# A change to a kernel

A Trainium2 kernel in Tile. Each change is traced through the code before it is run; then its result is given, and at the end why.

## The inputs

From the reference program:

~~~python
D_MODEL = 1024
BATCH = 1
SEQ = 512
DEPTH = 2
N_MIXERS = 2
N_HEADS = 16
HEAD_DIM = D_MODEL // N_HEADS
Q_BLOCK = 128
SSM_GROUP = 16
N_GROUPS = D_MODEL // SSM_GROUP
STATE = 64
D_FF = ((8 * D_MODEL // 3 + 127) // 128) * 128
CONV_W = 3
N_ATTN = (DEPTH + 1) // 2
N_SSM = DEPTH // 2
EPS = 1e-6
DT_MIN = 1e-3
DT_MAX = 1e-1
kernel_name = "hybrid_stickbreak_s5_convffn_adaln"
_drawn_inputs = setup_inputs
def setup_inputs(seed: int = 0) -> dict:
    key = jax.random.key(seed)
    ks = iter(jax.random.split(key, 40))
    nrm = lambda shape, std: jax.random.normal(next(ks), shape, jnp.float32) * std
    D, G, P, H, F = D_MODEL, N_GROUPS, STATE, SSM_GROUP, D_FF
    n_idx = jnp.arange(P, dtype=jnp.float32)
    inp = {}
    inp["x"] = nrm((BATCH, SEQ, D), 1.0)
    inp["c"] = nrm((BATCH, D), 1.0)
    inp["norm_mix"] = 1.0 + nrm((DEPTH, D), 0.02)
    inp["norm_ffn"] = 1.0 + nrm((DEPTH, D), 0.02)
    inp["w_mod"] = nrm((DEPTH, D, 6 * D), 0.5 * D ** -0.5)
    inp["b_mod"] = nrm((DEPTH, 6 * D), 0.02)
    inp["w_qkv"] = nrm((N_ATTN, D, 3 * D), D ** -0.5)
    inp["w_o_attn"] = nrm((N_ATTN, D, D), D ** -0.5)
    inp["w_in_ssm"] = nrm((N_SSM, D, D), D ** -0.5)
    inp["a_re"] = -0.5 + nrm((N_SSM, G, P), 0.01)
    inp["a_im"] = math.pi * n_idx + nrm((N_SSM, G, P), 0.01)
    inp["log_dt"] = jax.random.uniform(next(ks), (N_SSM, G), jnp.float32,
                                       math.log(DT_MIN), math.log(DT_MAX))
    inp["b_re"] = nrm((N_SSM, G, P, H), (2 * H) ** -0.5)
    inp["b_im"] = nrm((N_SSM, G, P, H), (2 * H) ** -0.5)
    inp["c_re"] = nrm((N_SSM, G, H, P), (2 * P) ** -0.5 * 4.0)
    inp["c_im"] = nrm((N_SSM, G, H, P), (2 * P) ** -0.5 * 4.0)
    inp["d_skip"] = nrm((N_SSM, D), 1.0)
    inp["w_glu"] = nrm((N_SSM, D, D), D ** -0.5)
    inp["b_glu"] = nrm((N_SSM, D), 0.02)
    inp["w_o_ssm"] = nrm((N_SSM, D, D), D ** -0.5)
    inp["w_up"] = nrm((DEPTH, D, 2 * F), D ** -0.5)
    inp["conv_w"] = nrm((DEPTH, CONV_W, 2 * F), CONV_W ** -0.5)
    inp["conv_b"] = nrm((DEPTH, 2 * F), 0.02)
    inp["w_down"] = nrm((DEPTH, F, D), F ** -0.5)
    inp["norm_out"] = 1.0 + nrm((D,), 0.02)
    inp["w_fin"] = nrm((D, 2 * D), 0.5 * D ** -0.5)
    inp["b_fin"] = nrm((2 * D,), 0.02)
    return inp
def setup_inputs(seed=0):
    import zlib
    import numpy as np
    out = dict(_drawn_inputs(seed))
    spreads = {}
    factors = {'norm_mix': 8.0,
     'norm_ffn': 7.087,
     'a_re': 64.0,
     'b_im': 2.688,
     'c_im': 2.677,
     'b_glu': 64.0,
     'conv_b': 7.45,
     'norm_out': 8.333,
     'b_re': 2.978,
     'c_re': 2.949,
     'b_fin': 2.902}
    for name, (base, spread) in spreads.items():
        noise = np.random.default_rng([zlib.crc32(name.encode()), seed]).standard_normal(out[name].shape)
        drawn = base * np.exp(spread * noise) if base else spread * noise
        out[name] = __import__('jax').numpy.asarray(drawn.astype(out[name].dtype))
    for name, factor in factors.items():
        out[name] = (out[name] * factor).astype(out[name].dtype)
    return out
~~~

## The kernel

This version passes the check below. Parts that the changes do not touch are left out, as marked.

~~~python
import math
from contextlib import ExitStack, contextmanager
from itertools import count
import concourse.bass as bass
import concourse.tile as tile
from concourse import mybir
F32 = mybir.dt.float32
F32R = mybir.dt.float32r
BF16 = mybir.dt.bfloat16
I32 = mybir.dt.int32
AF = mybir.ActivationFunctionType
ALU = mybir.AluOpType
PSUM = bass.MemoryType.PSUM
DRAM = bass.MemoryType.DRAM
P = 128
T = 512
D = 1024
KD = D // P
F = 2816
NF = F // P
NH = 16
HD = 64
NG = 64
NPAIR = NG // 2
GROUPS = (8, 8, 6)
CH = 8
NC = T // CH
EPS = 1e-6
NW = 5
STATK = 0
STATN = 2
HEADK = 6
HEADS = (1, 2)
HEADW = (4, 8, 11, 13, 13)
UPRE = 12
NACC = 6
NIDLE = (5, 2, 0, 9, 0)
USTG = (6, 7)
BGU = 2
PACE = 6.0
NHOLD = 2
APIN = 7
FILL = (7, 8, 13, 16)
FILL0 = (8, 10, 12, 14)
FILL7 = (6, 9, 12, 15)
TST = (0, 2, 3)
FINK = 5
FINV = 1
FINA = 8
FINS = 8
FINT = 1
FINL = 1
FORD = (0, 1, 2, 3, 4, 5, 6, 7)
FINC = 512
NGLU = 5
NU = 4
NPRE = 3
KPRE = 5
NWT = 6
TAIL = 3
QK = 'kq'
BGA = 3
ZM = ((1, 0), (1, 1), (3, 0), (3, 1))
TAUX = 7
CACT = (0, 4)
_COLS = [("c0", KD), ("norm_mix", 2 * KD), ("norm_ffn", 2 * KD), ("b_mod", 96), ("norm_out", KD),
         ("b_fin", 16), ("b_glu", KD), ("conv_w", 2 * 3 * 2 * NF), ("conv_b", 2 * 2 * NF),
         ("d_skip", KD), ("log_dt", NPAIR), ("a_re", NPAIR), ("a_im", NPAIR)]
_OFF = {}
# ... lines 70 to 73 left out
NSMALL = _n
NMOD = _OFF["conv_w"]
OUT_SHAPE = (2, D * T // 2)
def trunk(tc, I, out, tap=lambda *a: None):
    with ExitStack() as ctx:
        _trunk(ctx, tc, I, out, tap)
def _trunk(ctx, tc, I, out, tap):
    nc = tc.nc
    V, S, G, PE, SP = nc.vector, nc.scalar, nc.gpsimd, nc.tensor, nc.sync
    def pool(name, bufs=1, **kw):
        return ctx.enter_context(tc.tile_pool(name=name, bufs=bufs, **kw))
# ... lines 85 to 92 left out
    def pe_pin(ins):
        tc.keep_in_program_order(ins)
    def bank(p=None, name="ps"):
        p = p or mm
        return p.tile([P, 512], F32, tag="b", name=name)
    x = [xp.tile([P, T], F32, tag=f"x{k}", name=f"x{k}") for k in range(KD)]
    small = cp.tile([P, NSMALL], F32, tag="small", name="small")
    consts = cp.tile([P, 272], F32, tag="consts", name="consts")
    gctx = ExitStack()
    gvp = gctx.enter_context(tc.tile_pool(name="gemv", bufs=1, side="right"))
    cact = gvp.tile([P, D], F32, tag="cact", name="cact")
    crow = wp.tile([P, D], F32, tag="wraw", bufs=3, name="crow")[0:1, :]
    SP.dma_start(crow, I["c"])
    crows = wp.tile([P, D], F32, tag="wraw", bufs=3, name="crows")
# ... lines 107 to 111 left out
    ones = cp.tile([P, P], F32, tag="ones", name="ones")
    V.memset(ones, 1.0)
    V.memset(crows, 0.0)
    epst = cp.tile([P, 1], F32, tag="epst", name="epst")
    V.memset(epst, EPS)
    maskb = cp.tile([P, T], BF16, tag="maskb", name="maskb")
    def sm(name, i=0, n=KD):
        o = _OFF[name] + i
        return small[:, o:o + n]
    pin = {"head": []}
    line = {}
    def follow(eng, fn):
        with tc.issue_after(line[eng].ins) if eng in line else ExitStack():
            line[eng] = fn()
        return line[eng]
    def load_w(src, n=D, name="w", own=None, lined=False):
        raw = wp.tile([P, D], F32, tag="wraw", bufs=3, name=name + "_r")
        if isinstance(own, list):
            pin["load"] = SP.dma_start(raw, src)
            cols = slice(0, D // 2), slice(D // 2, D)
            for q, cs in enumerate(cols):
                pe_pin(S.activation(own[q], raw[:, cs], AF.Copy))
            for q, cs in enumerate(cols):
                pe_pin(V.tensor_tensor(own[2 + q], raw[:, cs], own[q].bitcast(F32), ALU.subtract))
            return own[:2], own[2:]
        if own:
            wh, wl = (own.tile([P, D], F32R, tag=name + g, name=name + g) for g in ("_h", "_l"))
        else:
            wh = wp.tile([P, D], F32R, tag="wH", bufs=NW, name=name + "_h")
            wl = wp.tile([P, D], F32R, tag="wL", bufs=NW, name=name + "_l")
        pin["load"] = SP.dma_start(raw[:, :n], src)
        order = follow if lined else lambda eng, fn: fn()
        order("S", lambda: S.activation(wh[:, :n], raw[:, :n], AF.Copy))
        pin["split"] = order("V", lambda: V.tensor_tensor(wl[:, :n], raw[:, :n], wh[:, :n].bitcast(F32), ALU.subtract))
        return wh, wl
    def mm3(ps, lhs, rhs, start, stop, pinned=False):
        (ah, al), (bh, bl) = lhs, rhs
        ins = PE.matmul(ps, ah, bh, start=start, stop=False)
        if pinned:
            tc.keep_in_program_order(ins)
        PE.matmul(ps, ah, bl, start=False, stop=False)
        PE.matmul(ps, al, bh, start=False, stop=stop)
    def head_w(srcs, nm):
        hx = ExitStack()
        own = hx.enter_context(tc.tile_pool(name=f"hw{nm}", bufs=1, side="right", reuse_waits="tile"))
        return hx, [load_w(src, name=f"{nm}{q}", own=own if q < 2 else None) for q, src in enumerate(srcs)]
    def wk(w, k):
        if isinstance(w[0], list):
            return tuple(half[k // 4][:, k % 4 * P:(k % 4 + 1) * P] for half in w)
        return w[0][:, k * P:(k + 1) * P], w[1][:, k * P:(k + 1) * P]
    raw = cp.tile([P, 112], F32, tag="modraw", name="modraw")
    mod = cp.tile([P, 112], F32, tag="mod", name="mod")
    G.memset(raw, 0.0)
    def gemv_step(col, pinned=True, w=None, load=True, lined=False, queue=SP, hold=ExitStack):
        if w is None:
            third = pin.get("third")
            if third and next(third[1]) % 3 == 2:
                w = third[0].tile([P, D], F32, tag="wg3", bufs=1, name=f"wg{col}")
            else:
                w = gvp.tile([P, D], F32, tag="wg", bufs=2, name=f"wg{col}")
# ... lines 172 to 178 left out
    def gemv_fin(col, n=KD):
        b = sm("b_mod", col, n) if col < 96 else sm("b_fin", col - 96, n)
        V.tensor_tensor(mod[:, col:col + n], raw[:, col:col + n], b, ALU.add)
    def mcol(l, v, j):
        return l * 48 + v * 8 + j
    bgq = []
    for l, v in [(0, 2), (0, 3), (0, 4), (0, 5)] + [(1, v) for v in range(6)] + [(2, 0), (2, 1)]:
        for j in range(KD):
            bgq.append((mcol(l, v, j), None))
        bgq.append((None, mcol(l, v, 0)))
    def bg(n, pinned=True, lined=False, queue=SP, hold=ExitStack):
        while n > 0 and bgq:
            c, f = bgq.pop(0)
            if c is None:
                gemv_fin(f)
            else:
                gemv_step(c, pinned, lined=lined, queue=queue, hold=hold)
                n -= 1
        if bgq and bgq[0][0] is None:
            gemv_fin(bgq.pop(0)[1])
    def scale_of(name, l, base):
        a = cp.tile([P, KD], F32, tag=f"A{name}{l}", name=f"A{name}{l}")
        V.scalar_tensor_tensor(a, mod[:, base:base + KD], 1.0, sm(name, l * KD), ALU.add, ALU.mult)
        return a
    HALF = (slice(0, T // 2), slice(T // 2, T))
    FULL = slice(0, T)
    def new_acc():
        return np_.tile([P, T], F32, tag="acc", bufs=1, name="acc")
    def acc_sq(acc, k, cr=FULL):
        if k == 0:
            S.activation(acc[:, cr], x[0][:, cr], AF.Square)
        else:
            sq = np_.tile([P, T], F32, tag="sq", bufs=2, name="sq")
            S.activation(sq[:, cr], x[k][:, cr], AF.Square)
            V.tensor_tensor(acc[:, cr], acc[:, cr], sq[:, cr], ALU.add)
    def rstd_new(acc):
        dg = np_.tile([P, T], F32, tag="dg", bufs=1, name="dg")
        return dict(acc=acc, ps=bank(aux, "stat"), dg=dg, bc=dg)
    def sqrt_table():
        warm = np_.tile([P, 64], F32, tag="warm", bufs=1, name="warm")[:, 0:1]
        tc.keep_in_program_order(S.activation(warm, ones[:, 0:1], AF.Abs_reciprocal_sqrt))
    def rstd_y(R, cr, pinned=False, more=(), between=lambda: None, ahead=False):
# ... lines 221 to 230 left out
        v, y, t = (np_.tile([P, 4 * w], F32, tag=g, bufs=2, name=g)[:, :t1 - t0] for g, w in (("nv", 1), ("ny", 4), ("ntm", 1)))
# ... lines 232 to 237 left out
    def rstd_stat(R, cr, pinned=False):
        ps, y = R["ps"][:, cr], R["dg"][:, cr]
        ins = PE.matmul(ps, ones, R["acc"][:, cr], start=True, stop=True)
        if pinned:
            pe_pin(ins)
        t = np_.tile([P, T], F32, tag="sq", bufs=2, name="ntw")[:, :cr.stop - cr.start]
        S.activation(y, ps, AF.Abs_reciprocal_sqrt, bias=epst, scale=1.0 / D)
        V.scalar_tensor_tensor(t, y, -0.5 / D, y, ALU.mult, ALU.mult)
        V.scalar_tensor_tensor(t, ps, D * EPS, t, ALU.add, ALU.mult)
        R["y"] = V.scalar_tensor_tensor(y, t, 1.5, y, ALU.add, ALU.mult)
    def new_h():
        hh = [hp_.tile([P, T], F32R, tag=f"hH{k}", name=f"hH{k}") for k in range(KD)]
        hl = [hp_.tile([P, T], F32R, tag=f"hL{k}", name=f"hL{k}") for k in range(KD)]
        return hh, hl
    def half_cols(ap, cr):
        return ap.rearrange("p (j c) -> p j c", j=CH)[:, :, cr.start // CH:cr.stop // CH]
    def norm_tile(h, k, bc, a, b, cr=FULL, pinned=False, first=None, mid=None):
        n = cr.stop - cr.start
        t = np_.tile([P, T], F32, tag="nt1", bufs=2, name="nt1")[:, :n]
        u = np_.tile([P, T], F32, tag="nt2", bufs=1, name="nt2")[:, :n]
# ... lines 258 to 270 left out
        if mid:
            mid()
        dve = V.tensor_tensor(hl, u, hf, ALU.subtract)
        keep(dve)
        pin["head"].append([act, aff, dve])
    def head_mm(R, h, a, b, hd):
# ... lines 277 to 279 left out
        for n, (k, cr) in enumerate(todo):
# ... lines 281 to 283 left out
            for q, (w, ps) in enumerate(hd):
# ... lines 285 to 288 left out
                else:
                    for half in range(2):
                        pe_pin(PE.matmul(ps[:, cr], wk(w, k)[half], h[0][k][:, cr], start=not half, stop=False))
            if not n:
                for w, ps in hd:
                    pe_pin(PE.matmul(ps[:, cr], wk(w, k)[0], h[1][k][:, cr], start=False, stop=False))
    @contextmanager
    def behind_head(pins=None):
        with ExitStack() as st:
            for ins in pin["head"][-1] if pins is None else pins:
                st.enter_context(tc.issue_after(ins.ins))
            yield
    def resid(mt, ps, gate, cr, acc2, perm, lined=False):
        xs, pv = x[mt][:, cr], ps[:, cr]
        if perm:
            xs = xs.rearrange("p (c j) -> p j c", j=CH)
            pv = half_cols(ps, cr)
        add = lambda: V.scalar_tensor_tensor(xs, pv, gate, xs, ALU.mult, ALU.add)
        follow("V", add) if lined else add()
        if acc2 is not None:
            acc_sq(acc2, mt, cr)
    def out_proj(wsrc, rhs, gcol, acc2, nm, tail=TAIL, perm=False, n=D, after=lambda: None, part=(), last=None, head=None, getw=None, step=lambda: None, early={}):
        nk = len(rhs)
        whole = KD - (tail if acc2 is not None else 0)
        lined = getw is not None
        getw = getw or (lambda mt: early[mt] if mt in early else load_w(wsrc(mt), n=n, name=f"{nm}{mt}"))
        def cols(ap, cr):
            return half_cols(ap, cr) if perm and cr != FULL else ap[:, cr]
        def run(ps, w, cr, mid={}, k0=0, pinned=False):
            for k in range(k0, nk):
                if k in mid:
                    mid[k]()
                mm3(cols(ps, cr), wk(w, k), (cols(rhs[k][0], cr), cols(rhs[k][1], cr)), k == 0, k == nk - 1, k in mid or pinned)
        def gate(mt):
            return mod[:, gcol + mt:gcol + mt + 1]
        part = list(part)
        if not part:
            for mt in range(NHOLD):
                w, ps = getw(mt), bank(name=f"{nm}{mt}")
                for k in range(nk - 1):
                    mm3(ps, wk(w, k), rhs[k], k == 0, False, True)
                part.append((w, ps, nk - 1))
        for mt in range(whole):
# ... lines 332 to 345 left out
        R = rstd_new(acc2)
# ... lines 347 to 350 left out
        for q, (mt, w, ps) in enumerate(ws):
            mid = {}
            if q == 1:
                mid[STATK if nk > 6 or last else STATN] = lambda: rstd_stat(R, ca, True)
            run(ps, w, cb, mid, pinned=True)
            if last and mt == KD - 1:
# ... lines 357 to 361 left out
    def up_src(l, i, s):
        r = (l * 2 * NF + 2 * i + s) * P
        return I["w_up"][r:r + P, :]
    def ffn(l, R, prep=None, last=None, hook=lambda: None):
# ... lines 366 to 369 left out
        with ExitStack() as fc:
            fp = fc.enter_context(tc.tile_pool(name=f"ffn{l}", bufs=1, reuse_waits="tile"))
            todo = []
            i0 = 0
            for gi, gn in enumerate(GROUPS):
                todo += [(up_src(l, i, s), D, f"up{l}_{i}_{s}") for i in range(max(i0, 2), i0 + gn) for s in range(2)]
                todo += [(I["w_down"][(l * KD + mt) * P:(l * KD + mt + 1) * P, i0 * P:(i0 + gn) * P], gn * P, f"dn{l}_{gi}_{mt}") for mt in range(KD)]
                i0 += gn
            made = []
            def split_next(lined=True):
                if todo:
                    src, n, nm = todo.pop(0)
                    made.append(load_w(src, n=n, name=nm, lined=lined))
            def take():
                if not made:
                    split_next(False)
                return made.pop(0)
            def conv(i, s, ps):
                mt = s * NF + i
                ca = fp.tile([P, T], F32, tag=f"ca{s}", bufs=2, name=f"ca{s}")
                cw = _OFF["conv_w"] + l * 3 * 2 * NF + mt
                cb = _OFF["conv_b"] + l * 2 * NF + mt
                tapw = [small[:, cw + q * 2 * NF:cw + q * 2 * NF + 1] for q in range(3)]
                follow("S", lambda: S.activation(ca, ps, AF.Identity, bias=small[:, cb:cb + 1], scale=tapw[2]))
                for q in (1, 2):
                    follow("V", lambda: V.scalar_tensor_tensor(ca[:, q:], ps[:, :T - q], tapw[2 - q], ca[:, q:], ALU.mult, ALU.add))
                return ca
            def unit_out(i, j, pss, nxt=lambda: None):
                cg = conv(i, 0, pss[0])
                nxt()
                m = bank(aux if i < 2 else mm, "gm") if prep else fp.tile([P, T], F32, tag="gm", bufs=1, name="gm")
                ga = m if prep else cg
                follow("S", lambda: S.activation(ga, cg, AF.Silu))
                cv = conv(i, 1, pss[1])
                follow("V", lambda: V.tensor_tensor(m, ga, cv, ALU.mult))
                nxt()
                gh = fp.tile([P, T], F32R, tag=f"gH{j}", name=f"gH{i}")
                gl = fp.tile([P, T], F32R, tag=f"gL{j}", name=f"gL{i}")
                follow("S", lambda: S.activation(gh, m, AF.Copy))
                follow("V", lambda: V.tensor_tensor(gl, m, gh.bitcast(F32), ALU.subtract))
                return gh, gl
            i0 = 0
            step = None
            credit = [0.0]
            def pace(us):
                credit[0] += us
                while credit[0] >= PACE:
                    credit[0] -= PACE
                    step()
            line.clear()
            for gi, gn in enumerate(GROUPS):
                gs = []
                i = i0
                if gi == 2:
                    hook()
                if gi == 0:
                    hx, ws = pin["hw"]
                    hd = [(q, s, ws[2 * q + s], bank(name=f"up{l}_{q}_{s}")) for q in range(2) for s in range(2)]
                    head_mm(R, h, a, b, [q[2:] for q in hd])
                    hx.close()
                    for q in range(len(HEADW)):
                        with behind_head(pin["head"][HEADW[q]]):
                            split_next(q > 2)
                    if not l:
                        bg(2, False, hold=behind_head)
                    pin["prep"] = [pin["split"]]
                    for q in range(2):
# ... lines 437 to 439 left out
                for i in range(i, i0 + gn):
# ... lines 441 to 447 left out
                    def nxt():
                        if not skip or not skip.pop():
                            split_next()
                    gs.append(unit_out(i, i - i0, av, nxt))
                    if l or (4, 0, 0)[gi] <= i - i0 < (8, 0, 6)[gi]:
                        bg(BGU if l else 1, lined=True)
                    pace(11.0)
                def after():
                    if l == 0 and gi < 2:
                        bg(1, lined=True)
                    pace(5.4)
                head = None
                if gi == 2 and prep:
                    while step():
                        pass
                    head = [I["w_in"][bi * P:(bi + 1) * P, :] for bi in range(4)], "win"
                R2 = out_proj(lambda mt: I["w_down"][(l * KD + mt) * P:(l * KD + mt + 1) * P, i0 * P:(i0 + gn) * P], gs, mcol(l, 5, 0),
                         acc2 if gi == 2 else None, f"dn{l}_{gi}_", tail=TAIL + (FINT if last else 0), n=gn * P, after=after, last=last if gi == 2 else None, head=head,
                         getw=lambda mt: take(), step=split_next)
                i0 += gn
            while step():
                pass
        return R2
    def attention(acc, sq7):
        with ExitStack() as av_, ExitStack() as ac:
            vp = av_.enter_context(tc.tile_pool(name="attnv", bufs=1, reuse_waits="tile"))
            otile = lambda i, nm: vp.tile([P, T], F32, tag=f"o{i}", name=nm)
            wgs = vp.tile([P, 4, D], F32, tag="vn", name="wgs")
            def wload(v, k):
                c = mcol(0, v, k)
                pe_pin(SP.dma_start(wgs[:, (2 * k + 1 - v) % 4, :], I["w_modT"][c * P:(c + 1) * P, :]))
# ... lines 479 to 482 left out
            a = cp.tile([P, KD], F32, tag="Amix0", name="Amix0")
            def loads(k):
                for v in (1, 0):
                    wload(v, k)
                raw = wp.tile([P, D], F32, tag="wraw", bufs=3, name=f"wv{k}_r")
                pin["load"] = SP.dma_start(raw, I["w_v"][k * P:(k + 1) * P, :])
                pe_pin(pin["load"])
                return raw
            def high(k):
                w = [wp.tile([P, D], F32R, tag=f"w{g.upper()}", bufs=NW, name=f"wv{k}_{g}") for g in "hl"]
                pe_pin(S.activation(w[0], raws[k], AF.Copy))
                return w
            def gv_mul(v, k):
                gemv_step(mcol(0, v, k), True, wgs[:, (2 * k + 1 - v) % 4, :], False)
            def gv(v, k):
                gv_mul(v, k)
                gv_act(v, k)
            def gv_act(v, k):
                c = mcol(0, v, k)
                pe_pin(S.activation(mod[:, c:c + 1], raw[:, c:c + 1], AF.Identity, bias=sm("b_mod", c, 1)))
                if v:
                    gain(k)
            def gain(k):
                wn = sm("norm_mix", k, 1)
                pe_pin(S.activation(a[:, k:k + 1], mod[:, mcol(0, 1, k):mcol(0, 1, k) + 1], AF.Identity, bias=wn, scale=wn))
            def prods(k, w):
                for i in vo:
                    nb, tt = divmod(i, 4)
                    mm3(vb[i], (h[0][k][:, tt * P:(tt + 1) * P], h[1][k][:, tt * P:(tt + 1) * P]),
                        (w[0][:, nb * 512:(nb + 1) * 512], w[1][:, nb * 512:(nb + 1) * 512]), k == 0, k == KD - 1, k == 0)
            R = rstd_new(acc)
            R["bc"] = {0: bank(aux, "rbc"), T // 2: bank(name="rbc")}
            rb = np_.tile([P, T], F32, tag="sq", bufs=2, name="rb")
            raw0 = wp.tile([P, D], F32, tag="wraw", bufs=3, name="wv0_r")
# ... lines 517 to 519 left out
            wv0 = [wp.tile([P, D], F32R, tag=f"w{g.upper()}", bufs=NW, name=f"wv0_{g}") for g in "hl"]
# ... lines 521 to 526 left out
            def dg(cr):
                for i in range(cr.start // P, cr.stop // P):
                    dst = R["dg"][:, i * P:(i + 1) * P]
                    if cr.start:
                        G.tensor_scalar(dst, ident, y[:, i:i + 1], 0.0, ALU.mult, ALU.add)
                    else:
                        pe_pin(S.activation(dst, ident, AF.Copy, scale=y[:, i:i + 1]))
            def rbc(cr):
                pe_pin(PE.matmul(R["bc"][cr.start][:, cr], ones, R["dg"][:, cr], start=True, stop=True))
            def high0(q):
                cs = slice(q * 512, (q + 1) * 512)
                pe_pin(S.activation(wv0[0][:, cs], raw0[:, cs], AF.Copy))
            def low0(q):
                cs = slice(q * 512, (q + 1) * 512)
                pe_pin(V.tensor_tensor(wv0[1][:, cs], raw0[:, cs], wv0[0][:, cs].bitcast(F32), ALU.subtract))
            h = new_h()
            nt = np_.tile([P, T], F32, tag="nt1", bufs=2, name="nt1_0")
            af = np_.tile([P, T], F32, tag="nt2", bufs=1, name="nt2_0")
            def norm0(cr):
                pe_pin(V.tensor_tensor(nt[:, cr], x[0][:, cr], R["bc"][cr.start][:, cr], ALU.mult))
            def affine0(cr):
                for dst in (h[0][0], af):
                    pe_pin(S.activation(dst[:, cr], nt[:, cr], AF.Identity, bias=mod[:, 0:1], scale=a[:, 0:1]))
            def rest0(cr):
                pe_pin(V.tensor_tensor(h[1][0][:, cr], af[:, cr], h[0][0][:, cr].bitcast(F32), ALU.subtract))
            ca, cb = HALF
            vo = (0, 1, 4, 5, 2, 3, 6, 7)
# ... lines 554 to 556 left out
            def prod0(tiles, terms):
                for i in tiles:
                    nb, tt = divmod(i, 4)
                    for p_, q in terms:
                        pe_pin(PE.matmul(vb[i], h[p_][0][:, tt * P:(tt + 1) * P], wv0[q][:, nb * 512:(nb + 1) * 512], start=p_ == 0 and q == 0, stop=False))
            HI, LO = ((0, 0), (0, 1)), ((1, 0),)
            dg(ca)
# ... lines 564 to 590 left out
            for k in range(1, KD):
                def mid():
                    nxt[0] = high(k + 1) if k < KD - 1 else None
                    pe_pin(V.tensor_tensor(w[1], raws[k], w[0].bitcast(F32), ALU.subtract))
                    if k < KD - 1:
                        gv(1, k + 1)
# ... lines 597 to 606 left out
            vn = vp.tile([P, 4, D], F32, tag="vn", name="vn")
# ... lines 608 to 615 left out
            warm = np_.tile([P, 64], F32, tag="warm", bufs=1, name="warm")[:, 0:1]
            pe_pin(S.activation(warm, ones[:, 0:1], AF.Sigmoid))
            ap = ac.enter_context(tc.tile_pool(name="attn", bufs=1, reuse_waits="tile"))
            pin["third"] = ap, count()
            kz = [[ap.tile([P, T], F32R, tag=f"kz{b}{h2}", name=f"kz{b}{h2}") for h2 in range(2)] for b in range(2)]
            for b in range(2):
                for h2 in range(2):
                    G.memset(kz[b][h2][(1 - h2) * HD:(2 - h2) * HD].bitcast(F32), 0.0)
            with behind_head([last_load]):
                SP.dma_start(sV[0:1, :].rearrange("o (a b) -> (o a) b", a=16), kz[0][0][HD:HD + 16, :D // 16].bitcast(F32))
            vs = [otile(i, f"vs{i}") for i in range(8)]
# ... lines 627 to 632 left out
            def v_diff(i, order):
                nb, tt = divmod(i, 4)
                dst = vn[:, tt, nb * 512:(nb + 1) * 512]
                order("V", lambda: V.tensor_tensor(dst, dst, vs[i], ALU.subtract))
            scale = HD ** -0.5
            oT = [None] * 8
# ... lines 639 to 641 left out
            qkw = {}
            def qk_load(pr, nm, lined=False):
                s = "qk".index(nm)
                qkw[pr, nm] = load_w(I["w_qk"][(2 * pr + s) * P:(2 * pr + s + 1) * P, :], name=f"w{nm}{pr}", lined=lined)
            def proj(pr, todo=None):
# ... lines 647 to 649 left out
                def unit(s, w, ps, k):
                    mm3(ps, wk(w, k), (h[0][k], h[1][k]), k == 0, k == KD - 1, pr > 0)
                    if k == KD - 1:
                        if todo is None:
                            evict(s, ps)
                        else:
                            todo.append(lambda: evict(s, ps))
                def evict(s, ps):
                    lo, hi = slice(0, HD), slice(HD, P)
                    if s:
                        kl = kz[pr % 2]
                        st = [ap.tile([P, T], F32R, tag=g, bufs=2, name=f"{g}{pr}") for g in ("kA", "kB")]
                    else:
                        st = [np_.tile([P, T], F32, tag=g, bufs=2, name=f"q_{g}{pr}").bitcast(F32R) for g in ("sq", "nt1")]
# ... lines 664 to 668 left out
                    for h2, (t, own, other) in enumerate(heads):
                        order("V", lambda: V.tensor_tensor(kl[h2][own] if s else t[other], ps[own], t[own].bitcast(F32), ALU.subtract))
                    r[s] = st + kl if s else st
                for nm in QK:
# ... lines 673 to 675 left out
            def z_row(pr, i, order=free):
# ... lines 677 to 688 left out
                for h2 in range(2):
                    om = ap.tile([P, n], F32, tag=f"om{i}", bufs=2, name="om")
# ... lines 691 to 694 left out
            def t_grp(pr, gi, order=free):
                js = ((0,), (1,), (2, 3))[gi]
                for h2 in range(2):
                    pt = bank(aux if pr >= TAUX else mm, name=f"t{pr}_{h2}_{gi}")
                    c = 0
                    for j in js:
                        for i in range(j, 4):
                            pe_pin(PE.transpose(pt[:, c:c + P], wts[pr][h2][i][:, j * P:(j + 1) * P], ident))
                            c += P
                    t = ap.tile([P, T], F32, tag="wT", bufs=NWT, name="wT")
                    order("S", lambda: S.activation(t[:, :c], pt[:, :c], AF.Identity, bias=ones[:, 0:1], scale=-1.0))
                    wT[pr, h2, gi] = t
# ... lines 707 to 746 left out
            def wsrc(mt):
                return I["w_oa"][mt * P:(mt + 1) * P, :]
# ... lines 749 to 752 left out
                def run(a, b):
                    for u in units[a:b]:
                        u()
# ... lines 756 to 800 left out
            def o_tiles(k):
                oh[k], ol[k] = (hp_.tile([P, T], F32R, tag=f"h{g}{k}", name=f"o{g}{k}") for g in "HL")
            def o_split(k, order=follow):
                o_tiles(k)
                order("S", lambda: S.activation(oh[k], oT[k], AF.Copy))
                order("V", lambda: V.tensor_tensor(ol[k], oT[k], oh[k].bitcast(F32), ALU.subtract))
            def out_w(mt):
                part.append([load_w(wsrc(mt), name=f"wo{mt}", lined=True), None])
            def out_w2():
                out_w(1)
                out_w(2)
# ... lines 812 to 814 left out
            def wo_unit(mt, k):
                if not k:
                    part[mt][1] = bank(name=f"wo{mt}")
                if oh[k] is None:
                    o_split(k)
                mm3(part[mt][1], wk(part[mt][0], k), (oh[k], ol[k]), k == 0, False, APIN < 8)
            def wo_units(ks, mts):
                return [lambda mt=mt, k=k: wo_unit(mt, k) for k in ks for mt in mts]
# ... lines 823 to 827 left out
            def half_w(mt, tags):
                early[mt] = load_w(wsrc(mt), name=f"wo{mt}", own=[otile(q, f"wo{mt}_{i}").bitcast(F32R) for i, q in enumerate(tags)])
# ... lines 830 to 832 left out
            R = out_proj(wsrc, list(zip(oh, ol)), mcol(0, 2, 0), acc2, "wo", part=[(w, ps, 7) for w, ps in part], early=early,
                         head=([up_src(0, q, s) for q in range(2) for s in range(2)], "upo"))
        return R
    sB = dram.tile([8, P, 2, 512], F32, tag="sB", name="sB")
    sC = dram.tile([8, P, 8, P], F32, tag="sC", name="sC")
    sT = dram.tile([8, P, 8, P], F32, tag="sT", name="sT")
    sR = dram.tile([8, P, 2, 256], F32, tag="sR", name="sR")
    sL = dram.tile([2, 8, NPAIR * P], F32, tag="sL", name="sL")
    decay = cp.tile([P, NPAIR], F32, tag="decay", name="decay")
    def ssm_prep(fc):
        pp = fc.enter_context(tc.tile_pool(name="prep", bufs=1, reuse_waits="tile"))
        E = G
        def cmul(orr, oi, ar, ai, br, bi, t1, t2, e=E):
            e.tensor_tensor(t1, ar, br, ALU.mult)
            e.tensor_tensor(t2, ai, bi, ALU.mult)
            e.tensor_tensor(orr, t1, t2, ALU.subtract)
            e.tensor_tensor(t1, ar, bi, ALU.mult)
            e.tensor_tensor(t2, ai, br, ALU.mult)
            e.tensor_tensor(oi, t1, t2, ALU.add)
        def bcast(ap, n):
            return ap.rearrange("p (q o) -> p q o", o=1).to_broadcast([P, ap.shape[1], n])
        def gen():
            pw = pp.tile([P, 2, 9, NPAIR], F32, tag="pw", name="pw")
            npi = pp.tile([P, 9, NPAIR], F32, tag="npi", name="npi")
            fr, fi = (pp.tile([P, NPAIR], F32, tag=g, name=g) for g in ("fr", "fi"))
            tc1 = ExitStack()
            pt_ = tc1.enter_context(tc.tile_pool(name="prept", bufs=1, reuse_waits="tile"))
            def v32(tag, n=NPAIR, dt=F32):
                return pt_.tile([P, n], dt, tag=tag, name=tag)
            def expo(dst, src):
                xx, k, r, p = (v32(f"e{q}") for q in range(4))
                ki = v32("eki", dt=I32)
                MAGIC = 12582912.0
# ... lines 866 to 885 left out
            NA = 9
            an, k, co, si = (pt_.tile([P, NA, NPAIR], F32, tag=g, name=g) for g in ("an", "sk", "co", "si"))
            for q in range(NA):
                V.tensor_scalar(an[:, q, :], ph, float(1 << q), None, ALU.mult)
            MAGIC = 12582912.0
# ... lines 891 to 907 left out
            tmp, tmp2 = (pt_.tile([P, 3, NPAIR], F32, tag=g, name=g) for g in ("c1", "c2"))
# ... lines 909 to 929 left out
            lf = pt_.tile([P, 2, 8, NPAIR], F32, tag="lf", name="lf")
            lt1, lt2 = (pt_.tile([P, 8, NPAIR], F32, tag=g, name=g) for g in ("lt1", "lt2"))
# ... lines 932 to 935 left out
            def lf_out():
                pt = bank(aux, "ptl")
                for m in range(4):
                    pe_pin(PE.transpose(pt[:, m * P:(m + 1) * P], lf[:, m // 2, m % 2 * 4:m % 2 * 4 + 4, :].rearrange("p a q -> p (a q)"), ident))
                lt = pt_.tile([P, 4, P], F32, tag="lt", name="lt")
                S.activation(lt.rearrange("p m n -> p (m n)"), pt, AF.Copy)
                SP.dma_start(sL.rearrange("r (s a) (q n) -> (a q) (r s) n", s=2, n=P), lt)
            HP = NPAIR // 2
            for hb in range(2):
                ps_ = slice(hb * HP, (hb + 1) * HP)
                tb = pt_.tile([P, 2, HP, NC], F32, tag="tb", name="tb")
                tt = pt_.tile([P, 2, HP, 32], F32, tag="tt", name="tt")
# ... lines 948 to 962 left out
            pb = tc2.enter_context(tc.tile_pool(name="prepb", bufs=1, reuse_waits="tile"))
            kza = pb.tile([P, 2, 112 + P], F32, tag="kz", name="kz")
            bda = pb.tile([P, 2, 2, 4, 32], F32, tag="bd", name="bd")
            E.memset(kza[:, :, :112], 0.0)
            E.memset(bda, 0.0)
            t1 = pb.tile([P, 4 * 144], F32, tag="t1", name="t1")
            t2 = pb.tile([P, 4 * 144], F32, tag="t2", name="t2")
            bb = pb.tile([P, 2, NPAIR, 16], F32, tag="bb", name="bb")
            ball = pb.tile([P, 2, NPAIR, 16], F32, tag="bl", name="ball")
            for ri in range(2):
                G.dma_start(ball[:, ri].rearrange("p a b -> p (a b)"), I[("b_re", "b_im")[ri]])
            def v3(t):
                return t[:, :512].rearrange("p (q o) -> p q o", o=16)
# ... lines 976 to 979 left out
            def direct(bi, bd, cl):
                pk = bank(aux, f"pk{bi}")
                for ri in range(2):
                    for q in range(4):
                        pe_pin(PE.matmul(pk[q * 32:(q + 1) * 32, :P], bd[:, ri, q, :], cl[:, ri, q, 0:8, :].rearrange("p a h -> p (a h)"), start=ri == 0, stop=ri == 1))
                kz = kza[:, bi % 2, :]
                S.activation(kz[:, 112:], pk[:, :P], AF.Copy)
                V.scalar_tensor_tensor(kz[:, 112:128], delta, sm("d_skip", bi, 1), kz[:, 112:128], ALU.mult, ALU.add)
            def t_out(bi, js):
                kz = kza[:, bi % 2, :]
                for j in js:
                    held(sT[bi].rearrange("(h j) g c -> j g h c", j=8)[j], kz[:, 112 - 16 * j:240 - 16 * j])
            def held(out, in_):
                tc.keep_in_program_order(SP.dma_start(out, in_))
            def load_bl(bi):
                put = held if bi else G.dma_start
                lam = pb.tile([P, 2, 512], F32, tag="lam", name="lam")
                bt = pb.tile([P, 2, 512], F32, tag="bt", name="bt")
                cs = slice(bi * 512, (bi + 1) * 512)
                for ri in range(2):
                    put(lam[:, ri, :], sL[ri, :, cs].rearrange("(o j) x -> o j x", o=1).to_broadcast([16, 8, 512]))
                    put(bt[:, ri, :], I[("b_reT", "b_imT")[ri]][:, cs].rearrange("h (o x) -> h o x", o=1).to_broadcast([16, 8, 512]))
                return lam, bt
            def cl_out(bi, cl):
                for ri in range(2):
                    for g2 in range(2):
                        held(sC[bi, ri * 64:ri * 64 + 64].rearrange("n (q g) c -> g n q c", g=2)[g2],
                             cl[g2 * 64:g2 * 64 + 64, ri, :, 1:, :].rearrange("n q a h -> n q (a h)"))
            owe = None
            nxt = load_bl(0)
            for bi in range(8):
                qs = slice(bi * 4, bi * 4 + 4)
                bl = pb.tile([P, 2, 512], F32, tag="bl", name="bl")
# ... lines 1013 to 1018 left out
                bc = pb.tile([P, 2, 4, 16], F32, tag="bc", name="bc")
# ... lines 1020 to 1022 left out
                cl = pb.tile([P, 2, 4, 9, 16], F32, tag="cl", name="cl")
                def v4(t):
                    return t[:, :4 * 144].rearrange("p (q a h) -> p q a h", q=4, a=9)
                def cpv(ap):
                    v = ap[:, :, qs].rearrange("p a q -> p q a")
                    return v.rearrange("p q (a o) -> p q a o", o=1).to_broadcast([P, 4, 9, 16])
                def cv(ri):
                    return bc[:, ri].rearrange("p q (o h) -> p q o h", o=1).to_broadcast([P, 4, 9, 16])
# ... lines 1031 to 1034 left out
                E.tensor_tensor(v4(t2), cv(1), cpv(pw[:, 0]), ALU.mult)
                E.tensor_tensor(cl[:, 1], v4(t1), v4(t2), ALU.subtract)
                bd = bda[:, bi % 2]
                for g2 in range(2):
# ... lines 1039 to 1055 left out
        def step():
            try:
                with behind_head(), behind_head(pin["prep"]):
                    next(g)
                return True
            except StopIteration:
                return False
        return step
    sU = dram.tile([8, CH, P, NC], F32, tag="sU", name="sU")
    sV = dram.tile([T + 1, D], F32, tag="sV", name="sV")
    def ssm(R):
# ... lines 1067 to 1069 left out
        with ExitStack() as zc:
            zp = zc.enter_context(tc.tile_pool(name="ssz", bufs=1, reuse_waits="tile"))
            zf = [zp.tile([P, T], F32, tag=f"z{k}", name=f"z{k}") for k in range(KD)]
            blk = [dict() for _ in range(8)]
            with ExitStack() as sc:
                tp = sc.enter_context(tc.tile_pool(name="sst", bufs=1, reuse_waits="tile"))
                def load_scan(bi):
                    d = blk[bi]
                    d["B"] = tp.tile([P, 2, 512], F32, tag="pB", bufs=2, name="pB")
                    d["R"] = tp.tile([P, 2, 256], F32, tag="pR", bufs=2, name="pR")
                    for g, src in (("B", sB), ("R", sR)):
                        follow("P", lambda: SP.dma_start(d[g].rearrange("p r n -> p (r n)"), src[bi].rearrange("p r n -> p (r n)")))
                def load_out(bi):
                    d = blk[bi]
                    d["T"] = tp.tile([P, 8, P], F32, tag="pT", bufs=2, name="pT")
                    d["C"] = tp.tile([P, 8, P], F32, tag="pC", bufs=2, name="pC")
                    for g, src in (("T", sT), ("C", sC)):
                        follow("P", lambda: SP.dma_start(d[g].rearrange("p r n -> p (r n)"), src[bi].rearrange("p r n -> p (r n)")))
# ... lines 1088 to 1095 left out
                sp = sc.enter_context(tc.tile_pool(name="ssm", bufs=1, reuse_waits="tile"))
                dense = []
                def run(n):
                    for q in range(min(n, len(dense))):
                        dense.pop(0)()
                def mm(*q, **kw):
                    pe_pin(PE.matmul(*q, **kw))
                def u_out(bi, ps):
                    d = blk[bi]
                    ut = sp.tile([P, CH, NC], F32, tag="ut", bufs=2, name="ut")
                    S.activation(ut, ps.rearrange("p (c j) -> p j c", j=CH), AF.Copy)
                    (S if bi < 4 else G).dma_start(sU[bi].rearrange("j p c -> p j c"), ut)
                    u = d["u"] = sp.tile([P, 8, NC], F32, tag="u", bufs=NU, name="u")
                    pin["u"] = SP.dma_start(u.rearrange("p g c -> p (g c)"), sU[bi].rearrange("j (h g) c -> h j (g c)", g=8))
                for bi in range(4):
                    u_out(bi, hd[bi][1])
                u_loads = pin["u"]
                bg(2)
                rhos = [sp.tile([P, 4, NC], F32, tag=f"rho{q}", name=f"rho{q}") for q in range(2)]
                sts = [sp.tile([P, 8, NC], F32, tag=f"st{q}", name=f"st{q}") for q in range(2)]
# ... lines 1116 to 1118 left out
                def st_scan(bi):
# ... lines 1120 to 1129 left out
                    R = d["R"]
# ... lines 1131 to 1133 left out
                    def tmp(tag, bufs=1):
                        return sp.tile([P, 2, 256], F32, tag=tag, bufs=bufs, name=tag)
# ... lines 1136 to 1138 left out
                    for ri in range(2):
                        V.tensor_tensor(m1[:, ri], m1[:, ri], m2[:, ri], (ALU.add, ALU.subtract)[ri])
                        V.tensor_tensor_scan(vr[:, ri], rho, m1[:, ri], 0.0, ALU.mult, ALU.add)
                    s1, s2 = tmp("m1", 2), tmp("m2")
                    V.tensor_tensor(s1, vr, cosb, ALU.mult)
                    V.tensor_tensor(s2, vr[:, ::-1, :], sinb, ALU.mult)
                    for ri in range(2):
                        pin["comb"] = V.tensor_tensor(s1[:, ri], s1[:, ri], s2[:, ri], (ALU.subtract, ALU.add)[ri])
                    d["s1"] = s1
                    if not bi:
                        st_state(bi)
                def st_state(bi, pins=()):
                    d = blk[bi]
                    st, s1 = sts[bi % 2], d["s1"]
                    d["st"] = st
                    with behind_head(pins):
                        for ri in range(2):
                            for g2 in range(2):
                                S.activation(st[ri * 64:ri * 64 + 64].rearrange("p (q g) c -> p q g c", g=2)[:, :, g2, 1:],
                                             s1[g2 * 64:g2 * 64 + 64, ri].rearrange("p (q c) -> p q c", q=4)[:, :, :NC - 1], AF.Copy)
                def st_out(bi):
# ... lines 1160 to 1167 left out
                    yn = d["yn"] = sp.tile([P, 8, 4, 16], F32, tag="yn", bufs=2, name="yn")
# ... lines 1169 to 1171 left out
                def st_tr(bi):
                    yn = blk[bi]["yn"]
                    for i in range(4):
                        pe_pin(PE.transpose(pz[:, i * P:(i + 1) * P], yn[:, 2 * i:2 * i + 2].rearrange("p i q h -> p (i q h)"), ident))
                    for i in range(2):
                        for g2 in range(2):
                            S.activation(zf[bi][g2 * 64:g2 * 64 + 64].rearrange("p (a i c) -> p a i c", a=4, i=2)[:, :, i, :],
                                         pz[i * 64:i * 64 + 64].rearrange("p (a g c) -> p a g c", a=4, g=2)[:, :, g2, :], AF.Gelu_apprx_tanh)
                    tap(f"z{bi}", zf[bi])
                def u_units(bi):
                    with behind_head(pin["head"][HEADW[bi - 4]]):
                        w = load_w(I["w_in"][bi * P:(bi + 1) * P, :], name=f"win{bi}")
                    ps = bank(name=f"u{bi}")
                    def unit(k):
                        mm3(ps, wk(w, k), (h[0][k], h[1][k]), k == 0, k == KD - 1, True)
                        if k == KD - 1:
                            u_out(bi, ps)
                    dense.extend(lambda k=k: unit(k) for k in range(KD))
                def glu_units(k):
                    with behind_head([u_loads]):
                        w = load_w(I["w_gluk"][k * P:(k + 1) * P, :], n=NGLU * P, name=f"wglk{k}")
                    S.activation(zh[0][k], zf[k], AF.Copy)
                    V.tensor_tensor(zh[1][k], zf[k], zh[0][k].bitcast(F32), ALU.subtract)
                    dense.extend(lambda mt=mt: mm3(gb[mt], wk(w, mt), (zh[0][k], zh[1][k]), k == 0, k == KD - 1, True) for mt in range(NGLU))
                def glu_w(mt):
                    return load_w(I["w_glu"][(mt - NGLU) * P:(mt - NGLU + 1) * P, :], name=f"wgl{mt}")
# ... lines 1198 to 1209 left out
                for s_ in range(2, 10):
                    st_out(s_ - 2)
                    if s_ < 8:
                        st_scan(s_)
                    if s_ + 1 < 8:
                        load_scan(s_ + 1)
                    if s_ < 8:
                        load_out(s_)
                    if s_ > 2:
                        if s_ == 3:
                            zh = new_h()
                            gb = [bank(name=f"glu{mt}") for mt in range(NGLU)]
                        glu_units(s_ - 3)
                    run(2)
                    st_tr(s_ - 2)
                    if s_ >= 8:
                        with behind_head([pin["comb"]]):
                            bg((1, 4)[s_ - 8], False)
                    run(100)
                gw, g5 = glu_w(NGLU), bank(aux, name=f"glu{NGLU}")
                for k in range(KD - 1):
                    mm3(g5, wk(gw, k), (zh[0][k], zh[1][k]), k == 0, False, True)
                glu_units(KD - 1)
                run(100)
                mm3(g5, wk(gw, KD - 1), (zh[0][KD - 1], zh[1][KD - 1]), False, True, True)
                gb.append(g5)
            gp = zc.enter_context(tc.tile_pool(name="ssg", bufs=1, reuse_waits="tile"))
            gz = []
            for mt in range(KD):
                if mt < len(gb):
                    ps = gb[mt]
                else:
                    w = glu_w(mt)
                    ps = bank(name=f"glu{mt}")
                    for k in range(KD):
                        mm3(ps, wk(w, k), (zh[0][k], zh[1][k]), k == 0, k == KD - 1)
                sg = gp.tile([P, T], F32, tag="sg", bufs=2, name="sgl")
                S.activation(sg, ps, AF.Sigmoid, bias=sm("b_glu", mt, 1))
                V.tensor_tensor(zf[mt], sg, zf[mt], ALU.mult)
                gh = gp.tile([P, T], F32R, tag=f"gzH{mt}", name=f"gzH{mt}")
                gl = gp.tile([P, T], F32R, tag=f"gzL{mt}", name=f"gzL{mt}")
                S.activation(gh, zf[mt], AF.Copy)
                V.tensor_tensor(gl, zf[mt], gh.bitcast(F32), ALU.subtract)
                gz.append((gh, gl))
                if mt >= len(gb):
                    bg(2)
            acc2 = new_acc()
            R = out_proj(lambda mt: I["w_os"][mt * P:(mt + 1) * P, :], gz, mcol(1, 2, 0), acc2, "wos", perm=True, after=lambda: bg(min(1, sum(q[0] is not None for q in bgq) - 24)),
# ... lines 1258 to 1260 left out
    warm0 = np_.tile([P, 64], F32, tag="warm", bufs=1, name="warm")[:, 0:1]
# ... lines 1262 to 1265 left out
    def idle(n, rhs=None):
        for q in range(n):
            pe_pin(PE.matmul(spare[:, :P], ones, ones if rhs is None else rhs[:, :P], start=True, stop=True))
# ... lines 1269 to 1275 left out
    for k in range(KD):
        sq = acc if k == 0 else np_.tile([P, T], F32, tag=("sq", "nt1")[k % 2], bufs=2, name="sq")
# ... lines 1278 to 1284 left out
    R = attention(acc, sq)
    for k in range(KD):
        tap(f"x1_{k}", x[k])
    R = ffn(0, R, prep=ssm_prep)
    for k in range(KD):
        tap(f"x2_{k}", x[k])
    R = ssm(R)
# ... lines 1292 to 1294 left out
    H = T // 2
    out_t = out[0].rearrange("(d t) -> d t", t=H)
    out_n = out[1].rearrange("(t d) -> t d", d=D)
    with ExitStack() as fctx:
        F_ = {}
        def hook():
            bg(1000)
            gctx.close()
            op = F_["op"] = fctx.enter_context(tc.tile_pool(name="fin", bufs=1, side="right", reuse_waits="tile"))
            F_["a"] = scale_of("norm_out", 0, mcol(2, 1, 0))
            sF = dram.tile([D], F32, tag="sF", name="sF")
            SP.dma_start(sF.rearrange("(k p) -> p k", p=P), b)
            F_["brow"] = op.tile([P, D], F32, tag="brow", name="brow")
            SP.dma_start(F_["brow"], sF.rearrange("(o d) -> o d", o=1).to_broadcast([P, D]))
        ca, cb = HALF
        def last(R):
            op, a, brow = F_["op"], F_["a"], F_["brow"]
            bcs, bci = R["bc"][:, ca], R["y"]
            sq = op.tile([P, T], F32, tag="sq", name="sq7")
            sqi = V.tensor_tensor(sq[:, cb], x[KD - 1][:, cb], x[KD - 1][:, cb], ALU.mult)
            xa = [op.tile([P, H], F32, tag=f"xa{k}", name=f"xa{k}") for k in range(KD)]
# ... lines 1316 to 1319 left out
            def tr(ks):
                for k in ks:
                    for tt in range(2):
                        pe_pin(PE.transpose(pt[2 * tt + k // 4][:, (k % 4) * P:(k % 4 + 1) * P], xa[k][:, tt * P:(tt + 1) * P], ident))
            y = rstd_y(R, cb, True, [sq], lambda: tr(range(FINK)))
            tr(range(FINK, KD))
            o2 = [op.tile([P, 2, H], F32, tag=f"o2{q}", name="fo") for q in range(4)]
            for q, k in enumerate(FORD):
                t = op.tile([P, H], F32, tag="t", bufs=4, name="ft")
                with behind_head([sqi] if k else [bci]), behind_head([R["nsd"]]) if q >= FINA else ExitStack():
                    if k < FINV:
                        V.tensor_tensor(t, x[k][:, ca], bcs, ALU.mult)
# ... lines 1332 to 1340 left out
            for q in [(1, n - 1)] + [(tt, c) for tt in range(2) for c in range(n) if (tt, c) != (1, n - 1)]:
# ... lines 1342 to 1344 left out
                o = op.tile([P, FINC], F32, tag="on", bufs=2 * n, name="fn")
# ... lines 1346 to 1354 left out
    def pack(w):
        k, m = w.shape
        return w.reshape(k // P, P, m // P, P).transpose(2, 1, 0, 3).reshape(m, k)
    def vec(v):
        return v.reshape(-1, P).T
    def pairs(v):
        return v.reshape(NPAIR, 2 * 64).T
    def pairs16(v):
        return v.reshape(NPAIR, P, 16).transpose(1, 0, 2).reshape(P, NPAIR * 16)
# ... lines 1364 to 1412 left out
def _assemble(o):
    import numpy as np
    return np.concatenate([o[0].reshape(D, T // 2).T, o[1].reshape(T // 2, D)], axis=0).reshape(1, T, D)
def kernel(**inputs):
    import concourse.bacc as bacc
    from concourse.bass_utils import run_bass_kernel_spmd
    arrays = {f"in_{k}_dram": v for k, v in _layout(inputs).items()}
    nc = bacc.Bacc("TRN2", target_bir_lowering=False, num_devices=1)
    aps = {k: nc.dram_tensor(f"in_{k}_dram", arrays[f"in_{k}_dram"].shape, F32, kind="ExternalInput").ap()
           for k in (n[3:-5] for n in arrays)}
    out = nc.dram_tensor("out_0_dram", OUT_SHAPE, F32, kind="ExternalOutput").ap()
    with tile.TileContext(nc, schedule_with_timeline_sim=True) as tc:
        trunk(tc, aps, out)
    r = run_bass_kernel_spmd(nc, [arrays], core_ids=[0])
    return _assemble(r.results[0]["out_0_dram"])
~~~

## The check

Each version is built for the chip and then run in the instruction-level simulator with its race detector on. The run must end, and the outputs must be finite and agree with the reference within bounds. A version can fail by a data race, a semaphore race, a deadlock, NaN or inf, wrong values, a read of memory that it has not written, or a refusal by the build. The simulator fills memory that was never written with NaN and refuses most reads of bytes that still belong to an earlier tile. Tile gives a tile its slot at its first write; tiles of one tag take their slots in the order in which the code first writes them, while other ready work may be reordered; a deadlock over slots is found when the kernel is built. The race detector takes semaphore waits and drains, with what follows from them, as order. Queue order serves between TensorE's matmuls and transposes, except in the row-tile case below; on another engine it does not order a compute instruction's write after an earlier compute instruction's read, whatever the distance. It also counts as data races, when nothing orders them, two engines on one PSUM bank and 32-partition quadrant, reads included; two matmuls from different row tiles of one tiling mode into one bank and quadrant; and two Pool instructions in which different Q7 cores both read or both write the same 16 partitions, the cores being counted from each operand's start partition. A wait on an engine's compute instruction covers its earlier compute instructions. Most reads of SBUF or PSUM bytes last written under another tensor's name are refused, padding included.

## Change 1, to the kernel above

~~~diff
--- before.py
+++ after.py
@@ -449,7 +449,7 @@
                         if not skip or not skip.pop():
                             split_next()
                     gs.append(unit_out(i, i - i0, av, nxt))
-                    if l or (4, 0, 0)[gi] <= i - i0 < (8, 0, 6)[gi]:
+                    if l or (4, 0, 0)[gi] <= i - i0 < (8, 2, 6)[gi]:
                         bg(BGU if l else 1, lined=True)
                     pace(11.0)
                 def after():
@@ -1191,7 +1191,7 @@
                     with behind_head([u_loads]):
                         w = load_w(I["w_gluk"][k * P:(k + 1) * P, :], n=NGLU * P, name=f"wglk{k}")
                     S.activation(zh[0][k], zf[k], AF.Copy)
-                    V.tensor_tensor(zh[1][k], zf[k], zh[0][k].bitcast(F32), ALU.subtract)
+                    pin["low"] = V.tensor_tensor(zh[1][k], zf[k], zh[0][k].bitcast(F32), ALU.subtract)
                     dense.extend(lambda mt=mt: mm3(gb[mt], wk(w, mt), (zh[0][k], zh[1][k]), k == 0, k == KD - 1, True) for mt in range(NGLU))
                 def glu_w(mt):
                     return load_w(I["w_glu"][(mt - NGLU) * P:(mt - NGLU + 1) * P, :], name=f"wgl{mt}")
@@ -1223,8 +1223,8 @@
                     run(2)
                     st_tr(s_ - 2)
                     if s_ >= 8:
-                        with behind_head([pin["comb"]]):
-                            bg((1, 4)[s_ - 8], False)
+                        with behind_head([pin["low"]]):
+                            bg((1, 2)[s_ - 8], False)
                     run(100)
                 gw, g5 = glu_w(NGLU), bank(aux, name=f"glu{NGLU}")
                 for k in range(KD - 1):
~~~

### Trace

1. The hunks, in order.
   - Hunk 1, in `ffn`: the upper bounds `(8, 0, 6)` become `(8, 2, 6)`, so with l = 0, gi = 1, units 0 and 1 call `bg(1, lined=True)`. It touches `bgq`, tag `wg` (bufs 2), and columns of `raw` and `mod`.
   - Hunk 2, in `glu_units`: the Vector subtraction that writes `zh[1][k]` is also stored as `pin["low"]`. No operand changes.
   - Hunk 3, in `ssm`: the hold on `bg` at s_ = 8 and 9 is `pin["low"]` instead of `pin["comb"]`, and the counts go from (1, 4) to (1, 2).

2. Hunk 1, trips. For l = 0 the window at gi = 0 is i - i0 in 4..7, four columns, unchanged. At gi = 1 the test was 0 <= j < 0, no trip; it is now 0 <= j < 2, so j = 0 and j = 1 take one column each and j = 2..7 take none. At gi = 2, j = 0..5 is unchanged. For l = 1 the `l or` makes the test true always, unchanged. The net effect is two columns earlier from gi = 1 on.

3. Does the total stay the same? `bgq` holds 12 vectors of 8 columns, 96 in all, minus what runs earlier. Hunk 1 takes two more; at s_ = 9 hunk 3 takes two fewer (4 to 2). After s_ = 9 the queue is at the same position as before. The later expression `min(1, sum(q[0] is not None for q in bgq) - 24)` therefore sees the same counts, as do the `bg` calls in `ffn(1)` and `bg(1000)` in `hook`.

4. Could a reader of `mod` now come before its writer in program order? Between gi = 1 and s_ = 9 the queue is two columns ahead, never behind, and it is equal afterwards. `gemv_fin` sits in the queue right behind its eight columns, and `bg` pops it either inside the loop or at its end. Every `mod` slice is thus complete at the same place or earlier. The reverse hazard, an early write over a value still in use, needs a column used twice; `mcol` gives each (l, v, j) its own column and each appears once in the list. Closed.

5. Slots for the new columns. `w = gvp.tile([P, D], F32, tag="wg", bufs=2, ...)`: a third load waits for the first column's product, which is earlier in program order. The `third` branch uses a tile of the attention pool; its reset is in lines left out, but calls from the same `ffn(0)` in gi = 0 already run after attention, so the new calls meet the same state. `gvp` lives until `gctx.close()` in `ffn(1)`. No space grows.

6. The lined order: `line["V"]` was set by `unit_out` just before (`follow("V", ...)` for `gl`), and the new products chain after that earlier instruction. The gemv body is left out in part; what is printed passes the same arguments as at gi = 0 and gi = 2. `pace(11.0)` then runs prep steps whose holds point at older instructions. Every edge points backwards, so there is no cycle here.

7. Is `pin["low"]` set before its first read? `glu_units(s_ - 3)` runs for s_ > 2, so k = 0 sets it at s_ = 3. At s_ = 8 it holds k = 5, at s_ = 9 k = 6. `behind_head` takes `ins.ins`; a Vector `tensor_tensor` result is already used so through `pin["split"]` and `pin["comb"]`. The key exists and the type fits.

8. Can the new hold deadlock? At s_ = 8 the subtraction needs `zf[5]`, written by `st_tr(5)` at s_ = 7; at s_ = 9 it needs `zf[6]`, from `st_tr(6)` at s_ = 8. Neither needs a gemv column. `zh` is allocated at s_ = 3, two tiles per k (high and low), and there is no wait on the held columns. For their slots the `wg` loads wait on older products, even with `pinned` False.

9. Does losing `pin["comb"]` uncover a hazard? It was a NoSync issue-order edge, with st_scan(7) at s_ = 7 its last setter. It protected no bytes: the columns touch `wg`, `raw`, `mod`, `small` and `cact`, while `comb` writes `s1`. Waits for data come from tracked accesses. The Trainium skill's VectorE page warns that the per-op DRAIN does not make a same-engine read-after-write safe; Tile emits the semaphore waits from access history, and `gemv_fin` reading `raw` is such an access.

10. Weighing: the riskiest new item is the hold on `pin["low"]` at s_ = 9, closed by `glu_units(s_ - 3)` preceding it with `zf[6]` made one trip earlier. The column arithmetic is unchanged, only its place moves. The forecast is a pass.

Verdict before the run: it passes the check (chance of passing: 91 in 100).

### Result

The version passed the check.

## Why change 1 passed

A near version read memory that it had not written, or went out of bounds:

~~~text
RuntimeError: Attempt to read data for sbuf tensor mod_110 (id: 23) accessed memory that's uninitialized
~~~

From that version to this one:

~~~diff
--- before.py
+++ after.py
@@ -450,5 +450,5 @@
                             split_next()
                     gs.append(unit_out(i, i - i0, av, nxt))
-                    if l or (4, 0, 0)[gi] <= i - i0 < (8, 0, 6)[gi]:
+                    if l or (4, 0, 0)[gi] <= i - i0 < (8, 2, 6)[gi]:
                         bg(BGU if l else 1, lined=True)
                     pace(11.0)
~~~

The weak point is the number of columns `bg` has taken from `bgq`. In the printed code each `mod` vector queued in `bgq` is written by `gemv_fin`, popped after its eight columns (`gv_act` in `attention` writes the vectors (0, 0) and (0, 1), which are not in the queue), and reads of `mod` come at fixed places in program order.

The diff lowers `bg((1, 4)[s_ - 8], ...)` to `(1, 2)`, so two columns fewer run at s_ = 9. The bound `(8, 2, 6)` gives them back: units 0 and 1 of gi = 1 in `ffn(0)` each call `bg(1, lined=True)`. From s_ = 9 on, the queue stands where the passing kernel had it, and before that it is never behind.

The near version differs only in that bound, `(8, 0, 6)`. It is two columns short after s_ = 9, and it stopped on `mod_110 ... uninitialized`: a vector's `gemv_fin` came after its read. The later calls did not make up the gap in time: the `after` of `ssm` takes at most one column per call, and `bg(1000)` in `hook` comes only in `ffn(1)`.

Which read failed is not named. Likely it is the `ssm` output gate at `mcol(1, 2, 0)` or a modulation vector read by `ffn(1)`; the counts between are partly left out. The rule, from the code and the message, is that a vector's `gemv_fin` must precede its first read.

The trace in hindsight. The forecast was right. Step 3 decided it: plus two at gi = 1, minus two at s_ = 9, 96 columns in all, recounted and correct; step 4 adds that the queue is never behind. Step 10 ranked the hold on `pin["low"]` as riskiest, but the near version's run puts the risk in the column count of step 3. Step 5 rests on left-out lines for the reset of `third`, step 6 on the partly left-out body of `gemv_step`, and the buffer list in step 9 on that body too. The pass settles those doubts for the simulator; a chip run is not run.

To carry over. When a change moves units of a background queue from one place to another, count the units taken up to each reader of the results: a running total no lower than before at every such reader is safe for those reads (inputs, slots and values still in use need their own look), and a lower one must still cover what that reader uses.
